# A change to a kernel

A Trainium2 kernel in Tile. Each change is traced through the code before it is run; then its result is given, and at the end why.

## The inputs

From the reference program:

~~~python
D_MODEL = 1024
BATCH = 1
SEQ = 256
DEPTH = 1
CHUNK = 64
RET_HEADS = 4
RET_HEAD_DIM = D_MODEL // 8
RET_WIDTH = RET_HEADS * RET_HEAD_DIM
POOL_WINDOWS = (2, 4, 8, 16)
POOL_GROUPS = len(POOL_WINDOWS)
POOL_GROUP_DIM = D_MODEL // 8
POOL_WIDTH = POOL_GROUPS * POOL_GROUP_DIM
MIX_WIDTH = RET_WIDTH + POOL_WIDTH
IN_WIDTH = 4 * RET_WIDTH + POOL_WIDTH
D_FF = ((8 * D_MODEL // 3 + 127) // 128) * 128
CONV_WIDTH = 3
ROPE_BASE = 10000.0
LN_EPS = 1e-5
RMS_EPS = 1e-6
DEEPNORM_ALPHA = (2.0 * DEPTH) ** 0.25
DEEPNORM_BETA = (8.0 * DEPTH) ** -0.25
Q_BLOCK = 128
HG_HEADS = 8
HG_DK = 128
HG_DV = D_MODEL // HG_HEADS
HG_KW = HG_HEADS * HG_DK
HG_VW = HG_HEADS * HG_DV
FOX_HEADS = 8
FOX_DH = 128
FOX_W = FOX_HEADS * FOX_DH
MEM_LEN = 256
MEM_HEADS = 4
MEM_DH = D_MODEL // MEM_HEADS
D_FF_2 = 2816
N_BRANCH = 2
EPS = 1e-6
IN_SPLITS = [HG_KW, HG_KW, HG_VW, HG_VW, FOX_W, FOX_W, FOX_W, FOX_HEADS, N_BRANCH * D_MODEL]
IN_COLS = sum(IN_SPLITS)
def setup_inputs(seed=0):
    out = dict(first_inputs(seed))
    for name, value in second_inputs(seed + 1).items():
        if name != "x":
            out[name + "_2"] = value
    return out
def setup_inputs(seed=0):
    import zlib
    import numpy as np
    out = dict(_drawn_inputs(seed))
    spreads = {}
    factors = {'conv_b': 8.0, 'b_gate_2': 8.0, 'ffn2_pre_g_2': 3.106, 'ffn2_post_g_2': 4.236}
    for name, (base, spread) in spreads.items():
        noise = np.random.default_rng([zlib.crc32(name.encode()), seed]).standard_normal(out[name].shape)
        drawn = base * np.exp(spread * noise) if base else spread * noise
        out[name] = __import__('jax').numpy.asarray(drawn.astype(out[name].dtype))
    for name, factor in factors.items():
        out[name] = (out[name] * factor).astype(out[name].dtype)
    return out
~~~

## The kernel

This version passes the check below. Parts that the changes do not touch are left out, as marked.

~~~python
from contextlib import ExitStack
import concourse.bass as bass
import concourse.tile as tile
from concourse import mybir
from concourse._compat import with_exitstack
F32 = mybir.dt.float32
F32R = mybir.dt.float32r
U8 = mybir.dt.uint8
AF = mybir.ActivationFunctionType
ALU = mybir.AluOpType
MULT, ADD, SUB, MIN, MAX = ALU.mult, ALU.add, ALU.subtract, ALU.min, ALU.max
D = 1024
T = 256
KD = 8
NFF = 22
LN_EPS = 1e-5
RMS_EPS = 1e-6
ALPHA = 2.0 ** 0.25
RING = 6
RAW = 6
SLOTS = 54
COLS = [
    ("pool_scale", 4), ("ln1_g", 8), ("ln1_b", 8), ("conv_w0", 22), ("conv_w1", 22), ("conv_w2", 22),
    ("conv_b", 22), ("ln2_g", 8), ("ln2_b", 8), ("f1_pre", 8), ("f1_post", 8), ("mix_pre", 8),
    ("lb0", 8), ("lb1", 8), ("hg_g", 8), ("b_gate", 16), ("mix_post", 8), ("mem_pre", 8),
    ("mem_kv", 8), ("mem_post", 8), ("f2_pre", 8), ("f2_post", 8), ("fox_b", 1),
]
COL = {}
_n = 0
for _name, _w in COLS:
    COL[_name] = _n
    _n += _w
NCOL = _n
TAB = [("fmask", 256), ("ident", 128), ("sel", 8)]
TAB1 = [("ropeC", 256), ("ropeS", 256), ("dt", 1024), ("win", 1536)]
TOFF = {}
_n = 0
for _name, _w in TAB:
    TOFF[_name] = (_n, _w)
    _n += _w
NTAB = _n
for _name, _w in TAB1:
# ... lines 43 to 45 left out
LEVELS = (0, 1, 2, 4, 8, 16)
MOFF = [0, 128, 192, 256, 320, 384, 448]
FILL1, FILL2, FILL3, FILL4 = ["k"] * 4, ["k"] * 4, ["v"] * 2, ["v"] * 2
def make_plan():
    plan = []
    cnt = {}
    def add(name, n=1):
        for _ in range(n):
            plan.append((name, cnt.setdefault(name, 0)))
            cnt[name] += 1
    def fill(kinds):
        for k in kinds:
            add("mk") if k == "k" else add("mv", 2)
# ... lines 59 to 81 left out
    add("brb", 8)
    add("gt", 8)
    add("ga", 8)
    add("bra", 8)
    add("wo2", 8)
    fill(FILL4)
    add("mq", 8)
    add("mo", 8)
    for _ in range(NFF):
        add("gate2"), add("up2")
    add("down2", NFF)
    return plan
PLAN = make_plan()
NP = len(PLAN)
class Stream:
    def __init__(self, nc, w, raw_p, ring_p):
        self.nc, self.w, self.raw_p, self.ring_p = nc, w, raw_p, ring_p
        self.raw = {}
        self.parts = {}
        self.n_dma = self.n_hi = self.n_split = self.n_take = self.n_done = 0
    def _dma(self):
        t = self.raw_p.tile([128, 1024], F32, tag="raw", name="raw")
        self.nc.sync.dma_start(out=t, in_=self.w[self.n_dma])
        self.raw[self.n_dma] = t
        self.n_dma += 1
    def _hi(self):
        self.prefetch()
        hi = self.ring_p.tile([128, 1024], F32R, tag="hi", name="whi")
        self.nc.scalar.copy(out=hi, in_=self.raw[self.n_hi])
        self.parts[self.n_hi] = hi
        self.n_hi += 1
    def _lo(self):
        i = self.n_split
        if self.n_hi <= i:
            self._hi()
        lo = self.ring_p.tile([128, 1024], F32R, tag="lo", name="wlo")
        self.nc.vector.tensor_sub(out=lo, in0=self.raw.pop(i), in1=self.parts[i])
        self.parts[i] = (self.parts[i], lo)
        self.n_split += 1
        self.prefetch()
    def prefetch(self):
        while self.n_dma < min(NP, self.n_split + RAW):
            self._dma()
    def take(self, name):
        i = self.n_take
        assert PLAN[i][0] == name, (i, PLAN[i], name)
        while self.n_split <= i:
            self._lo()
        self.n_take += 1
        return self.parts[i]
    def done(self, n=1):
        for _ in range(n):
            del self.parts[self.n_done]
            self.n_done += 1
    def pump(self, lag=1, most=None):
        if most is None:
            most = 1 if self.n_hi - self.n_take >= RING - 2 else 2
        while most and self.n_hi < min(NP, self.n_done - lag + RING):
            self._hi()
            most -= 1
        self.flush(1)
    def flush(self, keep=0):
        while self.n_split < self.n_hi - keep:
            self._lo()
@with_exitstack
def tile_model(ctx: ExitStack, tc: tile.TileContext, w, xT, memT, memt, cols, tabs, masks, wpool, wfb, outT):
    nc = tc.nc
    PE, ACT, DVE = nc.tensor, nc.scalar, nc.vector
    const = ctx.enter_context(tc.tile_pool(name="const", bufs=1))
    raw_p = ctx.enter_context(tc.tile_pool(name="raw", bufs=RAW))
    ring_p = ctx.enter_context(tc.tile_pool(name="ring", bufs=RING))
    act_p = ctx.enter_context(tc.tile_pool(name="act", bufs=SLOTS))
    t1_p = ctx.enter_context(tc.tile_pool(name="t1", bufs=10))
    sm_p = ctx.enter_context(tc.tile_pool(name="sm", bufs=8))
    acc_p = ctx.enter_context(tc.tile_pool(name="acc", bufs=5, space=bass.MemoryType.PSUM))
    att_p = ctx.enter_context(tc.tile_pool(name="att", bufs=2, space=bass.MemoryType.PSUM))
    st_p = ctx.enter_context(tc.tile_pool(name="st", bufs=1, space=bass.MemoryType.PSUM))
    ctx.enter_context(tc.manual_schedule())
    def slot(name, dt=F32, shape=(128, 2, 256)):
        return act_p.tile(list(shape), dt, tag="u2", name=name)
    def t1(name="t1", dt=F32):
        return t1_p.tile([128, 256], dt, tag="t1", name=name)
    def small(name, n=2):
        return sm_p.tile([128, n], F32, tag="sm", name=name)
    def acc():
        return acc_p.tile([128, 512], F32, tag="acc", name="acc")
    def att():
        return att_p.tile([128, 512], F32, tag="att", name="att")
    class Act:
        def __init__(self, name, n, dt=F32, lazy=True):
            self.name, self.dt, self.t = name, dt, [None] * ((n + 1) // 2)
        def __getitem__(self, k):
            if self.t[k // 2] is None:
                self.t[k // 2] = slot(f"{self.name}{k // 2}", self.dt)
            return self.t[k // 2][:, k % 2, :]
        def pair(self, k):
            self[2 * k]
            return self.t[k]
    class HL:
        def __init__(self, name, n):
            self.h, self.l = Act(name + "h", n, F32R), Act(name + "l", n, F32R)
        def __getitem__(self, k):
            return self.h[k], self.l[k]
    c_sb = const.tile([128, NCOL], F32, name="c_sb")
    tab = const.tile([128, NTAB], F32, name="tab")
    mk_sb = const.tile([128, MOFF[-1]], U8, name="mk_sb")
# ... lines 188 to 191 left out
    wfb_sb = const.tile([128, 64], F32, name="wfb_sb")
    ones = const.tile([128, 1], F32, name="ones")
    eps = const.tile([128, 4], F32, name="eps")
    dummy = const.tile([128, 1], F32, name="dummy")
    sel = const.tile([40, 8], F32R, name="sel")
    onerow = const.tile([8, 256], F32, name="onerow")
    lb = const.tile([128, 2, 8], F32, name="lb")
    a_buf = [const.tile([128, 3, 2, 128], F32, name=f"a_buf{i}") for i in range(2)]
    def col(name, i):
        return c_sb[:, COL[name] + i:COL[name] + i + 1]
    def tb(name):
        a, n = TOFF[name]
        return tab[:, a:a + n]
    ident = tb("ident")
    EPS_LN, EPS_RMS, EPS_HALF = eps[:, 0:1], eps[:, 1:2], eps[:, 2:3]
    ws = Stream(nc, w, raw_p, ring_p)
    def mm3(out, wp, ws_, xp, start, stop):
        wh, wl = ws_(wp[0]), ws_(wp[1])
        PE.matmul(out=out, lhsT=wh, rhs=xp[0], start=start, stop=False)
        PE.matmul(out=out, lhsT=wh, rhs=xp[1], start=False, stop=False)
        PE.matmul(out=out, lhsT=wl, rhs=xp[0], start=False, stop=stop)
    def mm3i(out, xp, xs, wp, ws_, start, stop):
        xh, xl = xs(xp[0]), xs(xp[1])
        wh, wl = ws_(wp[0]), ws_(wp[1])
        PE.matmul(out=out, lhsT=xh, rhs=wh, start=start, stop=False)
        PE.matmul(out=out, lhsT=xh, rhs=wl, start=False, stop=False)
        PE.matmul(out=out, lhsT=xl, rhs=wh, start=False, stop=stop)
    def ksl(k):
        return lambda t: t[:, k * 128:(k + 1) * 128]
    def tok(a):
        return slice(a * 128, (a + 1) * 128)
    def project(name, hl, ps=None):
        wp = ws.take(name)
        ps = ps if ps is not None else acc()[:, 0:256]
        for k in range(KD):
            mm3(ps, wp, ksl(k), hl[k], k == 0, k == KD - 1)
        ws.done()
        return ps
    def project_i(name, hl, before_k=None, after=None):
        ps = [acc(), acc()]
        for p in range(4):
            if before_k:
                before_k(2 * p)
                before_k(2 * p + 1)
            wp = ws.take(name)
            for kk in range(2):
# ... lines 238 to 242 left out
            if after:
                after()
            elif not before_k and p < 3:
                step()
        return ps
    def wave(names, hl, before_k=None, order=range(KD), K=KD):
        wps = [ws.take(n) for n in names]
        pss = [acc() for _ in names]
        order = list(order)
        for j, k in enumerate(order):
            if before_k:
                before_k(k)
            for wp, ps in zip(wps, pss):
                mm3(ps[:, 0:256], wp, ksl(k), hl[k], j == 0, j == K - 1)
        ws.done(len(names))
        return [ps[:, 0:256] for ps in pss]
    bg, bg2 = [], []
    def run_bg(q):
        if q:
            g = q.pop(0)
            try:
                next(g)
                q.insert(min(len(q), 1), g)
            except StopIteration:
                pass
    def tick(n=1):
        for q in (bg, bg2):
            for _ in range(n):
                run_bg(q)
    def step(n=1):
        ws.pump()
        tick(n)
    def drain_bg():
        while bg or bg2:
            tick()
    def tok_sum(st, c, parts):
        for a in range(2):
            for j, p in enumerate(parts):
                PE.matmul(out=st[:, c + a:c + a + 1], lhsT=p[:, tok(a)], rhs=ones, start=j == 0,
                          stop=j == len(parts) - 1)
    def bcast(out, v):
        for a in range(2):
            PE.matmul(out=out[:, tok(a)], lhsT=v[:, a:a + 1].to_broadcast([128, 128]), rhs=ident, start=True,
                      stop=True)
    def rstd_tok(st, c, scale, eps_ap, name, n=2):
        r = small(name, n)
        ACT.activation(out=r, in_=st[:, c:c + n], func=AF.Sqrt, scale=scale, bias=eps_ap)
        DVE.reciprocal(out=r, in_=r)
        return r
    class Presum:
        def __init__(self, n, name):
            self.s, self.first, self.pend, self.name = None, None, None, name
        def add(self, a):
            if self.first is None:
                self.first = a
                return
            if self.pend is not None:
                if self.s is None:
                    self.s = t1(self.name)
                    DVE.tensor_add(out=self.s, in0=self.first, in1=self.pend)
                else:
                    DVE.tensor_add(out=self.s, in0=self.s, in1=self.pend)
            self.pend = a
        def parts(self):
            return [self.s, self.pend]
    behind = []
    def catch_up():
        while behind:
            behind.pop(0)()
    def hilo(hl, k, src):
        ACT.copy(out=hl.h[k], in_=src)
        behind.append(lambda: DVE.tensor_sub(out=hl.l[k], in0=src, in1=hl.h[k]))
    def chain(a, b, per):
        ws.flush()
        a(0)
        for k in range(KD):
            if k + 1 < KD:
                a(k + 1)
            b(k)
            ws.flush()
            fill(per)
        fill_rest()
        fill_late()
    memhl = HL("mem", 8)
    mem_k = Act("mk", 8)
    mem_v = [[slot(f"mv{g}", shape=(128, 512)) for g in range(2)] for _ in range(0)]
    mem_vt = {}
    memR = {}
    filler = {"g": None}
    nmk = [0]
    nmv = [0]
    def fill_gen(kinds):
        late = None
        for kind in kinds:
            ps = att()
            if kind == "k":
                f = nmk[0]
                nmk[0] += 1
                wp = ws.take("mk")
                for k in range(KD):
                    mm3(ps[:, 0:256], wp, ksl(k), memhl[k], k == 0, k == KD - 1)
                    if k == 5 and late:
                        late()
                    if k < KD - 1:
                        yield
                ws.done()
                def late(ps=ps, f=f):
                    DVE.tensor_mul(out=mem_k[f], in0=ps[:, 0:256], in1=memR["bc"])
                    ws.pump()
            else:
                c = nmv[0]
                nmv[0] += 1
                wps = [ws.take("mv"), ws.take("mv")]
                mem_vt[c] = slot(f"mv{c}")
                for a in range(2):
                    for k in range(KD):
                        mm3i(ps[:, a * 256:(a + 1) * 256], memhl[k], lambda t: t[:, tok(a)], wps[k // 4],
                             lambda t: t[:, (k % 4) * 256:(k % 4 + 1) * 256], k == 0, k == KD - 1)
                        if a == 0 and k == 5 and late:
                            late()
                        if a == 0 or k < KD - 1:
                            yield
                ws.done(2)
                def late(ps=ps, vt=mem_vt[c]):
                    for b in range(2):
                        ACT.mul(vt[:, b, :], ps[:, b * 256:(b + 1) * 256], memR["tok"][:, b:b + 1])
                    ws.pump(1, 2)
            yield
        filler["late"] = late
    def fill_late():
        f = filler.pop("late", None)
        if f:
            f()
    def fill_start(kinds):
        filler["g"] = fill_gen(kinds)
    def fill(n):
        g = filler["g"]
        while g is not None and n:
            try:
                next(g)
            except StopIteration:
                filler["g"] = g = None
            n -= 1
    def fill_rest():
        fill(10 ** 6)
    x = Act("x", 8)
    for j in range(4):
        nc.scalar.dma_start(out=x.pair(j), in_=xT[:, j * 512:(j + 1) * 512])
    ws.prefetch()
    nc.gpsimd.dma_start(out=c_sb, in_=cols)
    nc.gpsimd.dma_start(out=rope_sb, in_=tabs[:, NTAB:NTAB + 512])
    for i in range(2):
        nc.gpsimd.dma_start(out=dt_sb[i], in_=tabs[:, NTAB + 512 * (i + 1):NTAB + 512 * (i + 2)])
    for i in range(3):
        nc.gpsimd.dma_start(out=win_sb[i], in_=tabs[:, NTAB + 512 * (i + 3):NTAB + 512 * (i + 4)])
    nc.gpsimd.dma_start(out=tab, in_=tabs[:, 0:NTAB])
# ... lines 399 to 405 left out
    for i in range(2):
        nc.gpsimd.memset(a_buf[i], 0.0)
    def preload(func):
        ACT.activation(out=dummy, in_=ones, func=func)
    warm = const.tile([128, 512], F32R, name="warm")
    DVE.memset(warm.bitcast(F32), 0.0)
# ... lines 412 to 415 left out
    def x_parts(k):
        if k % 2 == 0:
            j = k // 2
            ACT.copy(out=hl.h.pair(j), in_=x.pair(j))
            DVE.tensor_sub(out=hl.l.pair(j), in0=x.pair(j), in1=hl.h.pair(j))
    def after_p():
        ws.pump()
    pps = project_i("p", hl, before_k=x_parts, after=after_p)
    p_sb = [slot(f"p{a}", shape=(128, 512)) for a in range(2)]
    for a in range(2):
        ACT.copy(out=p_sb[a], in_=pps[a])
    ws.pump()
    vps = project_i("v", hl)
    v_sb = [slot(f"v{a}", shape=(128, 512)) for a in range(2)]
    for a in range(2):
        ACT.copy(out=v_sb[a], in_=vps[a])
    ws.pump()
    mixin = HL("mix", 8)
    ret = Act("ret", 4)
# ... lines 435 to 437 left out
    def rope(ps, out):
        sw = slot("sw")
        for p0, p1 in ((0, 64), (64, 0)):
            ACT.copy(out=sw[p0:p0 + 64], in_=ps[p1:p1 + 64])
        cs, sn = (rope_sb[:, i:i + 1, :].to_broadcast([128, 2, 256]) for i in range(2))
        DVE.tensor_mul(out=out, in0=ps, in1=cs)
        DVE.tensor_mul(out=sw, in0=sw, in1=sn)
        DVE.tensor_add(out=out, in0=out, in1=sw)
    def retention(h, qk):
# ... lines 447 to 451 left out
        DVE.tensor_mul(out=s[:, 0:256], in0=sc[:, 0:256], in1=dt)
        DVE.tensor_mul(out=s[:, 256:384], in0=sc[:, 256:384], in1=dt[:, 0:128])
# ... lines 454 to 457 left out
        PE.matmul(out=o[:, 128:256], lhsT=v_sb[1][:, hs], rhs=s[:, 256:384], start=False, stop=True)
        ACT.copy(out=ret[h], in_=o[:, 0:256])
        sq = t1("rsq")
        ACT.square(out=sq, in_=o[:, 0:256])
        yield
        st = st_p.tile([128, 512], F32, tag="st", name="st")
# ... lines 464 to 466 left out
        st = st_p.tile([128, 512], F32, tag="st", name="st")
        bcast(st[:, 256:512], r)
        DVE.tensor_mul(out=ret[h], in0=ret[h], in1=st[:, 256:512])
# ... lines 470 to 478 left out
    nc.gpsimd.tensor_copy(out=mk_sb, in_=mkf[:, 0:MOFF[-1]])
    nc.gpsimd.dma_start(out=wfb_sb, in_=wfb)
    def mem_prep():
        ss = small("mss", 4)
        for k in range(8):
            g = col("mem_kv", k)
            ACT.mul(memhl.h[k], mem_in[k], g)
            if k % 2:
                j = k // 2
                ACT.activation(out=mem_tok[j], in_=mem_tok[j], func=AF.Square, accum_out=ss[:, j:j + 1])
                yield
            DVE.scalar_tensor_tensor(out=memhl.l[k], in0=mem_in[k], scalar=g, in1=memhl.h[k], op0=MULT, op1=SUB)
        r = const.tile([128, 2], F32, name="memRt")
        DVE.tensor_add(out=r, in0=ss[:, 0:4:2], in1=ss[:, 1:4:2])
        ACT.activation(out=r, in_=r, func=AF.Sqrt, scale=1.0 / D, bias=EPS_RMS)
        DVE.reciprocal(out=r, in_=r)
        yield
        st = st_p.tile([128, 512], F32, tag="st", name="st")
        bcast(st[:, 256:512], r)
        rb = const.tile([128, 256], F32, name="memRb")
        ACT.copy(out=rb, in_=st[:, 256:512])
        memR["tok"], memR["bc"] = r, rb
    pooled = Act("pooled", 4)
    def pool_group(gi):
# ... lines 503 to 508 left out
        PE.matmul(out=o[:, 128:256], lhsT=p_sb[1][:, gs], rhs=wn[2], start=False, stop=True)
        ACT.copy(out=pooled[gi], in_=o[:, 0:256])
        yield
        y = att()
# ... lines 513 to 515 left out
        DVE.scalar_tensor_tensor(out=mixin.l[4 + gi], in0=y[:, 0:256], scalar=sc, in1=mixin.h[4 + gi],
                                 op0=MULT, op1=SUB)
    for gi in range(4):
        bg2.append(pool_group(gi))
    bg2.append(mem_prep())
    for h in range(4):
        qk = slot(f"qk{h}")
        ps = acc()
        for i, n in enumerate(("q", "k")):
            project(n, hl, ps[:, i * 256:(i + 1) * 256])
            if i == 0:
                step()
        rope(ps.rearrange("p (i t) -> p i t", i=2), qk)
        step()
        bg.append(retention(h, qk))
    gps = [acc(), acc()]
    for h in range(4):
        project("g", hl, gps[h // 2][:, (h % 2) * 256:(h % 2 + 1) * 256])
        step(2)
    drain_bg()
    preload(AF.Silu)
    for j in range(2):
        ACT.activation(out=sg.pair(j), in_=gps[j].rearrange("p (h t) -> p h t", h=2), func=AF.Silu)
    for j in range(2):
        DVE.tensor_mul(out=ret.pair(j), in0=ret.pair(j), in1=sg.pair(j))
        ACT.copy(out=mixin.h.pair(j), in_=ret.pair(j))
        DVE.tensor_sub(out=mixin.l.pair(j), in0=ret.pair(j), in1=mixin.h.pair(j))
    class LnSums:
        def __init__(self):
            self.z = Act("z", 8)
            self.s, self.q = Presum(8, "lns"), Presum(8, "lnq")
        def evac(self, f, ps):
            z = self.z[f]
            DVE.scalar_tensor_tensor(out=z, in0=x[f], scalar=ALPHA, in1=ps, op0=MULT, op1=ADD)
            sq = t1("lsq")
            ACT.square(out=sq, in_=z)
            self.s.add(z)
            self.q.add(sq)
        def finish(self, f1, f2):
            fill(f1)
            st = st_p.tile([128, 512], F32, tag="st", name="st")
            tok_sum(st, 0, self.s.parts())
            tok_sum(st, 2, self.q.parts())
            m = small("lnm")
            v = small("lnv")
# ... lines 561 to 564 left out
            DVE.tensor_scalar_max(out=v, in0=v, scalar1=0.0)
            ACT.activation(out=r[:, 0:2], in_=v, func=AF.Sqrt, scale=1.0, bias=EPS_LN)
            DVE.reciprocal(out=r[:, 0:2], in_=r[:, 0:2])
            DVE.scalar_tensor_tensor(out=r[:, 2:4], in0=m, scalar=-1.0, in1=r[:, 0:2], op0=MULT, op1=MULT)
            fill(f2)
            st2 = st_p.tile([128, 512], F32, tag="st", name="st")
# ... lines 571 to 573 left out
        def norm(self, k):
            z = self.z[k]
            DVE.tensor_mul(out=z, in0=z, in1=self.st[:, 0:256])
            DVE.tensor_add(out=z, in0=z, in1=self.st[:, 256:512])
        def affine(self, k, xk, g, b):
            ACT.activation(out=xk, in_=self.z[k], func=AF.Identity, scale=col(g, k), bias=col(b, k))
    ln = LnSums()
    pss = wave(["wo1"] * 4, mixin, order=[4, 5, 6, 7, 0, 1, 2, 3])
    for f in range(4):
        ln.evac(f, pss[f])
        step()
    for f in range(4, 8):
        ln.evac(f, project("wo1", mixin))
        if f < 7:
            step()
    drain_bg()
    preload(AF.Sqrt)
    fill_start(FILL1)
    ln.finish(5, 9)
    preload(AF.Silu)
    x1 = Act("x1", 8)
    hl = HL("h", 8)
    def ln1_k(k):
        ln.affine(k, x1[k], "ln1_g", "ln1_b")
        ACT.copy(out=hl.h[k], in_=x1[k])
        DVE.tensor_sub(out=hl.l[k], in0=x1[k], in1=hl.h[k])
    hid = HL("hid0", NFF)
    def conv_gate(f, pg):
        h = t1("ch")
        ACT.activation(out=h, in_=pg, func=AF.Identity, scale=col("conv_w2", f), bias=col("conv_b", f))
        catch_up()
        DVE.scalar_tensor_tensor(out=h[:, 1:256], in0=pg[:, 0:255], scalar=col("conv_w1", f), in1=h[:, 1:256],
                                 op0=MULT, op1=ADD)
        DVE.scalar_tensor_tensor(out=h[:, 2:256], in0=pg[:, 0:254], scalar=col("conv_w0", f), in1=h[:, 2:256],
                                 op0=MULT, op1=ADD)
        ACT.activation(out=h, in_=h, func=AF.Silu)
        return h
    def conv_val(f, h, pv):
        DVE.tensor_mul(out=h, in0=h, in1=pv)
        hilo(hid, f, h)
        ws.pump()
    chain(ln.norm, ln1_k, 3)
    pss = wave(["gate0", "val0"] * 2, hl)
# ... lines 617 to 623 left out
    def down(name, hid, evac):
# ... lines 625 to 627 left out
        for f in range(8):
            ps = acc()
            for k in range(NFF):
# ... lines 631 to 635 left out
                if n % 8 == 0:
                    ws.done()
                    if n < 176:
                        ws.pump()
            evac(f, ps[:, 0:256])
            if f == 1:
                preload(AF.Sqrt)
    lb_t = [small(f"lb{i}", 8) for i in range(3)]
    def lb_make():
        l0, l1 = c_sb[:, COL["lb0"]:COL["lb0"] + 8], c_sb[:, COL["lb1"]:COL["lb1"] + 8]
        m, e0, e1 = lb_t
        DVE.tensor_max(m, l0, l1)
        DVE.tensor_sub(out=e0, in0=l0, in1=m)
        DVE.tensor_sub(out=e1, in0=l1, in1=m)
        ACT.activation(out=e0, in_=e0, func=AF.Exp)
        ACT.activation(out=e1, in_=e1, func=AF.Exp)
        DVE.tensor_add(out=m, in0=e0, in1=e1)
        DVE.reciprocal(out=m, in_=m)
        DVE.tensor_mul(out=lb[:, 0, :], in0=e0, in1=m)
        DVE.tensor_scalar(out=lb[:, 1, :], in0=lb[:, 0, :], scalar1=-1.0, scalar2=1.0, op0=MULT, op1=ADD)
# ... lines 656 to 658 left out
    class Rms:
        def __init__(self, name, n=8):
            self.p = Presum(n, name)
        def add_sq(self, src):
            sq = t1("sq")
            ACT.square(out=sq, in_=src)
            self.p.add(sq)
        def stage1(self, scale=1.0 / D, e=None):
            self.st = st_p.tile([128, 512], F32, tag="st", name="st")
            tok_sum(self.st, 0, self.p.parts())
            self.r = rstd_tok(self.st, 0, scale, EPS_RMS if e is None else e, "rstd")
        def stage2(self):
            bcast(self.st[:, 256:512], self.r)
            self.bc = self.st[:, 256:512]
        def to_sbuf(self):
            b = t1_p.tile([128, 256], F32, tag="rbc", name="rbc", bufs=2)
            ACT.copy(out=b, in_=self.bc)
            self.bc = b
    class Post:
        def __init__(self):
            self.f = Act("f", 8)
            self.rms = Rms("pf")
        def evac(self, f, ps):
            ACT.copy(out=self.f[f], in_=ps)
            self.rms.add_sq(ps)
        def finish(self, half, f1, f2):
            fill(f1)
            if half:
                self.rms.stage1(4.0 / D, EPS_HALF)
            else:
                self.rms.stage1()
            fill(f2)
            self.rms.stage2()
        def apply(self, k, g):
            f = self.f[k]
            DVE.tensor_mul(out=f, in0=f, in1=self.rms.bc)
            DVE.scalar_tensor_tensor(out=x[k], in0=f, scalar=col(g, k), in1=x[k], op0=MULT, op1=ADD)
    class Pre:
        def __init__(self, g):
            self.g, self.hl, self.rms = g, HL("h", 8), Rms("px")
        def make(self, k):
            g = col(self.g, k)
            ACT.mul(self.hl.h[k], x[k], g)
            DVE.scalar_tensor_tensor(out=self.hl.l[k], in0=x[k], scalar=g, in1=self.hl.h[k], op0=MULT, op1=SUB)
            self.rms.add_sq(x[k])
        def in_wave(self, k):
            if k == 6:
                self.rms.stage1()
    def swiglu(names, pre):
        hid = HL("hid", NFF)
        gate, up, dn = names
        def gate_evac(pg):
            catch_up()
            g = t1("sw_g")
            DVE.tensor_mul(out=g, in0=pg, in1=pre.rms.bc)
            ACT.activation(out=g, in_=g, func=AF.Silu)
            return g
        def up_evac(f, g, pu):
            u = t1("sw_u")
            DVE.tensor_mul(out=u, in0=pu, in1=pre.rms.bc)
            DVE.tensor_mul(out=u, in0=u, in1=g)
            hilo(hid, f, u)
            ws.pump()
        pss = wave([gate, up] * 2, pre.hl, before_k=pre.in_wave)
        pre.rms.stage2()
        preload(AF.Silu)
        pre.rms.to_sbuf()
        pg = project(gate, pre.hl)
        for f in range(2):
            g = gate_evac(pss[2 * f])
            ws.pump(1, 1)
            up_evac(f, g, pss[2 * f + 1])
        g = gate_evac(pg)
        ws.pump()
        up_evac(2, g, project(up, pre.hl))
        for f in range(3, NFF):
            g = gate_evac(project(gate, pre.hl))
            ws.pump()
            up_evac(f, g, project(up, pre.hl))
        post = Post()
        down(dn, hid, post.evac)
# ... lines 740 to 744 left out
    def ln2_k(k):
        ln.affine(k, x2[k], "ln2_g", "ln2_b")
        pre.make(k)
# ... lines 748 to 755 left out
    oa = Act("oa", 8)
    oa_rms = Presum(8, "poa")
    i_sb = {}
    hg_done = []
    def hgrn(hp, qa, ka, fa):
        A = a_buf[hp % 2]
# ... lines 762 to 764 left out
        def odd(v, m):
            return v.rearrange("p n (j two c) -> p n j two c", two=2, c=m)[:, :, :, 1, :]
        def level_mm(m):
            n = 64 if m else 128
            s = att()[:, 0:4 * n].rearrange("p (g c) -> p g c", c=n)
            for t in range(2):
                for h in range(2):
                    q = qa[:, h:h + 1, tok(t)]
                    PE.matmul(out=s[:, 2 * t + h, :], lhsT=ka[:, h, tok(t)], rhs=odd(q, m)[:, 0] if m else q[:, 0],
                              start=True, stop=True)
            return s
        Ad = A[:, 0:2].rearrange("p t h c -> p (t h) c")
        def merge(s, m):
            li = LEVELS.index(m)
            mk = mk_sb[:, MOFF[li]:MOFF[li + 1]].unsqueeze(1).to_broadcast([128, 4, MOFF[li + 1] - MOFF[li]])
            if m == 0:
                DVE.copy_predicated(Ad, mk, s)
            else:
                DVE.copy_predicated(odd(Ad, m), mk.rearrange("p n (j c) -> p n j c", c=m),
                                    s.rearrange("p n (j c) -> p n j c", c=m))
        s = level_mm(0)
        merge(s, 0)
        DVE.tensor_mul(out=qa, in0=qa, in1=fa)
        yield
        for m in (1, 2, 4, 8, 16, 32, 64):
# ... lines 790 to 792 left out
            else:
                for j, b in enumerate(range(0, 128, 2 * m)):
                    ACT.copy(out=Ad[b:b + m, :, b + m:b + 2 * m], in_=s[b:b + m, :, j * m:(j + 1) * m])
            tv = Tm.rearrange("p (j two) -> p j two", two=2)
            qv = qa.rearrange("p h (j two m) -> p (h j) two m", two=2, m=m)
# ... lines 798 to 812 left out
        for h in range(2):
            PE.matmul(out=s[:, h * 128:(h + 1) * 128], lhsT=ka[:, h, 0:128], rhs=qa[:, h, 128:256], start=True,
                      stop=True)
        ACT.copy(out=A[:, 2], in_=s[:, 0:256].rearrange("p (h c) -> p h c", h=2))
        yield
        o = att()
# ... lines 819 to 823 left out
        ov = o.rearrange("p (h t) -> p h t", h=2)
        ACT.copy(out=oa.pair(hp), in_=ov)
        for h in range(2):
            sq = t1("osq")
            ACT.square(out=sq, in_=ov[:, h, :])
            oa_rms.add(sq)
        hg_done.append(hp)
    ips = project_i("ia", hl, after=ws.pump, before_k=pre.in_wave)
    pre.rms.stage2()
    preload(AF.Sigmoid)
    pre.rms.to_sbuf()
    def i_evac(g, ips):
        i_sb[g] = [slot(f"i{g}{a}", shape=(128, 512)) for a in range(2)]
        for a in range(2):
            ACT.mul(i_sb[g][a], ips[a], pre.rms.r[:, a:a + 1])
    hn = HL("hn", 8)
    hn_k = [0]
    def hn_make():
        if hn_k[0] == 0:
            i_evac(0, ips)
        for k in range(hn_k[0], hn_k[0] + 2):
            z = t1("hz")
            DVE.scalar_tensor_tensor(out=z, in0=x[k], scalar=col("mix_pre", k), in1=pre.rms.bc, op0=MULT, op1=MULT)
            catch_up()
            hilo(hn, k, z)
        hn_k[0] += 2
        ws.pump()
    i_evac(1, project_i("ia", hl, after=hn_make))
    catch_up()
    hl = hn
    credit = {"h": 0.0}
    def mix_step(rate=0.65):
        ws.pump()
        credit["h"] += rate
        if credit["h"] >= 1.0:
            credit["h"] -= 1.0
            run_bg(bg)
        run_bg(bg2)
    for hp in range(4):
        qa, ka, fa = slot("qa"), slot("ka"), slot("fa")
        for h in range(2):
            hd = 2 * hp + h
            ps = project("fa", hl)
            z = t1("fz")
            ACT.activation(out=z, in_=ps, func=AF.Sigmoid)
            ACT.activation(out=fa[:, h, :], in_=z, func=AF.Identity, scale=lb[:, 1, hd:hd + 1],
                           bias=lb[:, 0, hd:hd + 1])
            ACT.activation(out=ka[:, h, :], in_=fa[:, h, :], func=AF.Identity, scale=-1.0, bias=1.0)
            mix_step()
            ps = project("qa", hl)
            z = t1("qz")
            ACT.activation(out=z, in_=ps, func=AF.Sigmoid)
            DVE.tensor_mul(out=qa[:, h, :], in0=ps, in1=z)
            mix_step()
        bg.append(hgrn(hp, qa, ka, fa))
    wfb_h = const.tile([128, 64], F32R, name="wfb_h")
    wfb_l = const.tile([128, 64], F32R, name="wfb_l")
    chl = const.tile([40, 256], F32R, name="chl")
    DVE.memset(chl.bitcast(F32), 0.0)
    ACT.copy(out=wfb_h, in_=wfb_sb)
    DVE.tensor_sub(out=wfb_l, in0=wfb_sb, in1=wfb_h)
    ACT.copy(out=sel, in_=tb("sel")[0:40, :])
    fps = acc()
    for k in range(KD):
        mm3(fps[0:8, 0:256], (wfb_h, wfb_l), lambda t: t[:, k * 8:(k + 1) * 8], hl[k], k == 0, k == KD - 1)
    def fox_c():
        z, nz, e = t1("cz"), t1("cn"), t1("ce")
        z, nz, e = z[0:8, :], nz[0:8, :], e[0:8, :]
        DVE.tensor_scalar_add(out=z, in0=fps[0:8, 0:256], scalar1=c_sb[0:8, COL["fox_b"]:COL["fox_b"] + 1])
        DVE.scalar_tensor_tensor(out=nz, in0=z, scalar=-1.0, in1=z, op0=MULT, op1=MIN)
        ACT.activation(out=e, in_=nz, func=AF.Exp)
        ACT.activation(out=e, in_=e, func=AF.Ln, bias=1.0)
        yield
        DVE.scalar_tensor_tensor(out=z, in0=z, scalar=0.0, in1=e, op0=MIN, op1=SUB)
        DVE.tensor_tensor_scan(nz, onerow, z, 0.0, op0=MULT, op1=ADD)
        ACT.copy(out=chl[0:8, :], in_=nz)
        DVE.tensor_sub(out=chl[32:40, :], in0=nz, in1=chl[0:8, :])
    ob = HL("ob", 8)
    vb_sb = {}
    def fox(h, qk):
        vb = vb_sb[h // 4]
        hs = slice((h % 4) * 128, (h % 4 + 1) * 128)
# ... lines 906 to 914 left out
        DVE.tensor_tensor_reduce(out=p[:, 0:128], in0=sc[:, 0:128], in1=fm[:, 128:256], scale=1.0, scalar=3e38,
                                 op0=ADD, op1=MIN, accum_out=mn[:, 0:1])
        DVE.tensor_tensor_reduce(out=p[:, 128:384], in0=sc[:, 256:512], in1=fm, scale=1.0, scalar=3e38,
                                 op0=ADD, op1=MIN, accum_out=mn[:, 1:2])
        yield
        ACT.activation(out=p[:, 0:128], in_=p[:, 0:128], func=AF.Exp, scale=-1.0, bias=mn[:, 0:1],
                       accum_out=sm[:, 0:1])
        ACT.activation(out=p[:, 128:384], in_=p[:, 128:384], func=AF.Exp, scale=-1.0, bias=mn[:, 1:2],
                       accum_out=sm[:, 1:2])
        DVE.reciprocal(out=sm, in_=sm)
        DVE.tensor_scalar_mul(out=p[:, 0:128], in0=p[:, 0:128], scalar1=sm[:, 0:1])
        DVE.tensor_scalar_mul(out=p[:, 128:384], in0=p[:, 128:384], scalar1=sm[:, 1:2])
# ... lines 927 to 930 left out
        pT = slot("fpT", shape=(128, 512))
        ACT.copy(out=pT[:, 0:384], in_=pt[:, 0:384])
        yield
        o = att()
        PE.matmul(out=o[:, 0:256], lhsT=vb[0][:, hs], rhs=pT[:, 0:256], start=True, stop=False)
        PE.matmul(out=o[:, 128:256], lhsT=vb[1][:, hs], rhs=pT[:, 256:384], start=False, stop=True)
        ACT.copy(out=ob.h[h], in_=o[:, 0:256])
        yield
        DVE.tensor_sub(out=ob.l[h], in0=o[:, 0:256], in1=ob.h[h])
    bg2.append(fox_c())
    nscale = -1.0 / float(128) ** 0.5
    for g in range(2):
        vps = project_i("vb", hl, after=mix_step)
        vb_sb[g] = [slot(f"vb{g}{a}", shape=(128, 512)) for a in range(2)]
        for a in range(2):
            ACT.copy(out=vb_sb[g][a], in_=vps[a])
        for h in range(4 * g, 4 * g + 4):
            qkh = slot("fqk")
            ps = project("kb", hl)
            ACT.copy(out=qkh[:, 1, :], in_=ps)
            mix_step()
            ps = project("qb", hl)
            ACT.mul(qkh[:, 0, :], ps, nscale)
            mix_step()
            bg2.append(fox(h, qkh))
    gates = Act("gates", 8)
    raw = []
    for f in range(8):
        ps = project("gt", hl)
        if bg2 or raw and f < 2:
            ACT.activation(out=gates[f], in_=ps, func=AF.Identity, bias=col("b_gate", f))
            raw.append(f)
        else:
            ACT.activation(out=gates[f], in_=ps, func=AF.Sigmoid, bias=col("b_gate", f))
        mix_step()
    while bg2:
        run_bg(bg2)
    yb = Act("yb", 8)
    for f in range(8):
        ACT.copy(out=yb[f], in_=project("brb", ob))
        mix_step()
    for f in raw:
        ACT.activation(out=gates[f], in_=gates[f], func=AF.Sigmoid)
    for f in range(8):
        ps = project("gt", hl)
        z = t1("gz")
        ACT.activation(out=z, in_=ps, func=AF.Sigmoid, bias=col("b_gate", 8 + f))
        DVE.tensor_mul(out=yb[f], in0=yb[f], in1=z)
        mix_step()
    u = HL("u", 8)
    sgs = Act("sgs", 8)
    def u_make(h):
        catch_up()
        DVE.scalar_tensor_tensor(out=sgs[h], in0=oa[h], scalar=col("hg_g", h), in1=sgs[h], op0=MULT, op1=MULT)
        hilo(u, h, sgs[h])
    n_u = 0
    for h in range(8):
        ps = project("ga", hl)
        z = t1("gz")
        ACT.activation(out=z, in_=ps, func=AF.Sigmoid)
        DVE.tensor_mul(out=sgs[h], in0=ps, in1=z)
        mix_step(1.0)
        while n_u < h and n_u // 2 in hg_done and n_u < h:
            u_make(n_u)
            n_u += 1
    drain_bg()
    for h in range(n_u, 8):
        u_make(h)
    catch_up()
    y = HL("y", 8)
    orms = Rms("x")
    orms.p = oa_rms
    def y_evac(f, pa):
        DVE.tensor_mul(out=gates[f], in0=gates[f], in1=orms.bc)
        DVE.tensor_mul(out=gates[f], in0=pa, in1=gates[f])
        DVE.tensor_add(out=gates[f], in0=gates[f], in1=yb[f])
        catch_up()
        hilo(y, f, gates[f])
    def o_rms(k):
        if k == 4:
            preload(AF.Sqrt)
            orms.stage1()
        if k == 7:
            orms.stage2()
            orms.to_sbuf()
    pss = wave(["bra"] * 4, u, before_k=o_rms)
    ws.pump()
    ps4 = project("bra", u)
    for f in range(4):
        y_evac(f, pss[f])
        ws.pump(1, 1)
    y_evac(4, ps4)
    ws.pump()
    for f in range(5, 8):
        y_evac(f, project("bra", u))
        ws.pump()
    catch_up()
    preload(AF.Sqrt)
    post = Post()
    pss = wave(["wo2"] * 4, y)
    for f in range(4):
        post.evac(f, pss[f])
        ws.pump()
    for f in range(4, 8):
        post.evac(f, project("wo2", y))
        if f < 7:
            ws.pump()
    fill_start(FILL4)
    post.finish(False, 5, 5)
    pre = Pre("mem_pre")
    chain(lambda k: post.apply(k, "mix_post"), pre.make, 4)
    mq = Act("mq", 8)
    mo_in = HL("moi", 8)
    att_done = []
    def mem_att(h):
        sc = att()
        for a in range(2):
            for e in range(2):
                PE.matmul(out=sc[:, a * 256:(a + 1) * 256], lhsT=mq[2 * h + e][:, tok(a)], rhs=mem_k[2 * h + e],
                          start=e == 0, stop=e == 1)
        p = slot("mp")
        mn, sm = small("mmn"), small("msm")
        DVE.tensor_reduce(out=mn, in_=sc.rearrange("p (a s) -> p a s", a=2), axis=mybir.AxisListType.X, op=MIN)
        for a in range(2):
            ACT.activation(out=p[:, a, :], in_=sc[:, a * 256:(a + 1) * 256], func=AF.Exp, scale=-1.0,
                           bias=mn[:, a:a + 1], accum_out=sm[:, a:a + 1])
        DVE.reciprocal(out=sm, in_=sm)
# ... lines 1058 to 1064 left out
        pT = slot("mpT")
        ACT.copy(out=pT, in_=pt.rearrange("p (s t) -> p s t", s=2))
        yield
        o = att()
# ... lines 1069 to 1072 left out
        ov = o.rearrange("p (e t) -> p e t", e=2)
        ACT.copy(out=mo_in.h.pair(h), in_=ov)
        DVE.tensor_sub(out=mo_in.l.pair(h), in0=ov, in1=mo_in.h.pair(h))
        att_done.append(h)
    pss = wave(["mq"] * 4, pre.hl, before_k=pre.in_wave)
    pre.rms.stage2()
    preload(AF.Exp)
    pre.rms.to_sbuf()
    R = pre.rms.bc
    ps4 = project("mq", pre.hl)
    def mq_evac(f, ps):
        DVE.scalar_tensor_tensor(out=mq[f], in0=ps, scalar=-1.0 / 16.0, in1=R, op0=MULT, op1=MULT)
    for f in range(4):
        mq_evac(f, pss[f])
        if f % 2:
            bg.append(mem_att(f // 2))
    tick(2)
    ws.pump(1, 1)
    mq_evac(4, ps4)
    for f in range(5, 8):
        mq_evac(f, project("mq", pre.hl))
        if f % 2:
            bg.append(mem_att(f // 2))
        ws.pump()
        tick(2)
    def mo_k(k):
        if k in (2, 4, 6):
            tick(2)
        while k // 2 not in att_done:
            tick()
    post = Post()
    pss = wave(["mo"] * 4, mo_in, before_k=mo_k)
    preload(AF.Sqrt)
    for f in range(4):
        post.evac(f, pss[f])
        ws.pump()
    for f in range(4, 8):
        post.evac(f, project("mo", mo_in))
        if f < 7:
            ws.pump()
    post.finish(False, 0, 0)
    pre = Pre("f2_pre")
# ... lines 1115 to 1117 left out
    for k in range(8):
        post2.apply(k, "f2_post")
        if k % 2:
            nc.sync.dma_start(out=outT[:, (k - 1) * 256:(k + 1) * 256], in_=x.pair(k // 2))
def _tables():
    import numpy as np
    tabs = np.zeros((128, NTAB1), np.float32)
    def put(name, v):
        a, n = TOFF[name]
        tabs[:v.shape[0], a:a + n] = v
# ... lines 1128 to 1138 left out
        same = (j // 64) == (i // 64)
# ... lines 1140 to 1164 left out
def _pieces(inputs):
    import numpy as np
    def ii(a):
        K, F = a.shape
        v = a.reshape(K // 128, 128, F // 128, 128).transpose(2, 0, 1, 3).reshape(-1, 8, 128, 128)
        return v.transpose(0, 2, 1, 3).reshape(-1, 128, 1024)
    def tokens(a, n):
        K, F = a.shape
        per = 1024 // n
        v = a.reshape(K // 128 // per, per, 128, F // n, n).transpose(3, 0, 2, 1, 4)
        return v.reshape(-1, 128, 1024)
# ... lines 1176 to 1191 left out
    p["gt"] = ii(w2[:, 7 * c + 8:])
    p["bra"], p["brb"], p["wo2"] = ii(a["w_branch_a_2"][0]), ii(a["w_branch_b_2"][0]), ii(a["w_out_2"][0])
    p["mq"], p["mo"] = ii(a["w_mq_2"][0]), ii(a["w_mo_2"][0])
    wkv = a["w_mkv_2"][0]
    p["mk"], p["mv"] = ii(wkv[:, :c]), tokens(wkv[:, c:], 256)
    out = np.empty((NP, 128, 1024), np.float32)
    for i, (name, n) in enumerate(PLAN):
        out[i] = p[name][n]
    wfb = w2[:, 7 * c:7 * c + 8].reshape(8, 128, 8).transpose(1, 0, 2).reshape(128, 64)
    return out, wfb
def kernel(**inputs):
# ... lines 1203 to 1209 left out
    def feat(t):
        return t.reshape(T, 8, 128).transpose(2, 1, 0).reshape(128, 2048)
# ... lines 1212 to 1236 left out
    args = [nc.dram_tensor(k, v.shape, mybir.dt.from_np(v.dtype), kind="ExternalInput").ap() for k, v in arrays.items()]
    args.append(nc.dram_tensor("out_0_dram", (128, 2048), F32, kind="ExternalOutput").ap())
# ... lines 1239 to 1244 left out
~~~

## The check

Each version is built for the chip and then run in the instruction-level simulator with its race detector on. The run must end, and the outputs must be finite and agree with the reference within bounds. A version can fail by a data race, a semaphore race, a deadlock, NaN or inf, wrong values, a read of memory that it has not written, or a refusal by the build. The simulator fills memory that was never written with NaN and refuses most reads of bytes that still belong to an earlier tile. Tile gives a tile its slot at its first write; tiles of one tag take their slots in the order in which the code first writes them, while other ready work may be reordered; a deadlock over slots is found when the kernel is built. The race detector takes semaphore waits and drains, with what follows from them, as order. Queue order serves between TensorE's matmuls and transposes, except in the row-tile case below; on another engine it does not order a compute instruction's write after an earlier compute instruction's read, whatever the distance. It also counts as data races, when nothing orders them, two engines on one PSUM bank and 32-partition quadrant, reads included; two matmuls from different row tiles of one tiling mode into one bank and quadrant; and two Pool instructions in which different Q7 cores both read or both write the same 16 partitions, the cores being counted from each operand's start partition. A wait on an engine's compute instruction covers its earlier compute instructions. Most reads of SBUF or PSUM bytes last written under another tensor's name are refused, padding included.

## Change 1, to the kernel above

~~~diff
--- before.py
+++ after.py
@@ -16,9 +16,9 @@
 LN_EPS = 1e-5
 RMS_EPS = 1e-6
 ALPHA = 2.0 ** 0.25
-RING = 6
-RAW = 6
-SLOTS = 54
+RING = 9
+RAW = 11
+SLOTS = 50
 COLS = [
     ("pool_scale", 4), ("ln1_g", 8), ("ln1_b", 8), ("conv_w0", 22), ("conv_w1", 22), ("conv_w2", 22),
     ("conv_b", 22), ("ln2_g", 8), ("ln2_b", 8), ("f1_pre", 8), ("f1_post", 8), ("mix_pre", 8),
@@ -100,27 +100,26 @@
         self.parts = {}
         self.n_dma = self.n_hi = self.n_split = self.n_take = self.n_done = 0
     def _dma(self):
-        t = self.raw_p.tile([128, 1024], F32, tag="raw", name="raw")
-        self.nc.sync.dma_start(out=t, in_=self.w[self.n_dma])
+        t = self.raw_p.tile([128, 1024], F32R, tag="raw", name="raw")
+        self.nc.sync.dma_start(out=t.bitcast(F32), in_=self.w[self.n_dma])
         self.raw[self.n_dma] = t
         self.n_dma += 1
     def _hi(self):
         self.prefetch()
         hi = self.ring_p.tile([128, 1024], F32R, tag="hi", name="whi")
-        self.nc.scalar.copy(out=hi, in_=self.raw[self.n_hi])
+        self.nc.scalar.copy(out=hi, in_=self.raw[self.n_hi].bitcast(F32))
         self.parts[self.n_hi] = hi
         self.n_hi += 1
     def _lo(self):
         i = self.n_split
         if self.n_hi <= i:
             self._hi()
-        lo = self.ring_p.tile([128, 1024], F32R, tag="lo", name="wlo")
-        self.nc.vector.tensor_sub(out=lo, in0=self.raw.pop(i), in1=self.parts[i])
+        lo = self.raw.pop(i)
+        self.nc.vector.tensor_sub(out=lo, in0=lo.bitcast(F32), in1=self.parts[i])
         self.parts[i] = (self.parts[i], lo)
         self.n_split += 1
-        self.prefetch()
     def prefetch(self):
-        while self.n_dma < min(NP, self.n_split + RAW):
+        while self.n_dma < min(NP, self.n_done + RAW):
             self._dma()
     def take(self, name):
         i = self.n_take
@@ -133,6 +132,7 @@
         for _ in range(n):
             del self.parts[self.n_done]
             self.n_done += 1
+        self.prefetch()
     def pump(self, lag=1, most=None):
         if most is None:
             most = 1 if self.n_hi - self.n_take >= RING - 2 else 2
~~~

### Trace

1. Hunks in order.
- Constants: `RING` 6→9, `RAW` 6→11, `SLOTS` 54→50. Touches tags "raw", "hi", "u2".
- `_dma`: the raw tile becomes F32R, filled through `t.bitcast(F32)`.
- `_hi`: reads the raw tile through a bitcast.
- `_lo`: tag "lo" disappears, the subtraction is in place in the raw tile, and its trailing `prefetch` goes.
- `prefetch`: bound moves from `n_split + RAW` to `n_done + RAW`.
- `done`: ends with `prefetch`.
No PSUM tag changes.

2. Space per partition. A raw, hi or lo tile is 1024*4 = 4096 B; a "u2" tile is 2*256*4 = 2048 B. Before: 6*4096 + 12*4096 + 54*2048 = 184320 B. After: 11*4096 + 9*4096 + 50*2048 = 184320 B. The sum is unchanged, so space closes in bytes.

3. Dtypes. The DMA destination is viewed as F32 and the source is F32, so there is no cast on the SP queue. ScalarE copies F32 to F32R, and VectorE writes F32R from F32 minus F32R. Is an F32 writer under an F32R matmul operand refused? `chl` and `warm` are F32R tiles with an F32 memset through the same bitcast. Here VectorE rewrites every element as F32R before the matmul, all 1024 columns. No refusal follows from a printed line.

4. In-place subtraction. `tensor_sub(out=lo, in0=lo.bitcast(F32), in1=self.parts[i])` has identical input and output addresses. The Trainium skill's vector page gives `tensor_tensor` no two-port mode, so each element is read ahead of its own write. ScalarE's read of raw must precede this write: `in1` is the hi tile that the ScalarE copy produces, so the wait on that copy covers its read too. Both inputs start at partition 0. Value: raw − hi, as before.

5. Raw ring, first trips. `ws.prefetch()` with n_done = 0 issues DMAs 0..10 into 11 slots. `pump` allows n_hi < 0 − 1 + 9 = 8, so `raw[7]` exists. After the first `done`, n_done = 1 and DMA 11 takes the slot of piece 0, whose lo matmuls have been traced. Middle: a wave takes n_done..n_done+3 and needs only `raw[n_done+3]`; the pump limit n_done+7 is below n_done+10. Last: `min(NP, ...)` stops it. Could `done` precede a last reader? In `project`, `wave` and `fill_gen` it stands after the matmuls; in `down` it comes at n % 8 == 0, with part of the loop left out. The hi ring reuses piece i−9, already done. No cycle shows here.

6. The question left is "u2": 50 slots where there were 54. A tile holds its slot from first write to last traced access, so live tiles are counted in code order. Early phases: during `swiglu("f1")`, x 4, `hid` 11+11, pre.hl 8, memhl 8, mem_k 4 make 46. The first gate phase: x1 4, hid 22, hl 8, memhl 8, mem_k 2, total 44. These fit.

7. Mixing phase, base. x: 4. `hn`: 8, needed by "gt" and "ga". memhl: 8, needed by FILL4 after wo2. mem_k: 4 (eight features, from FILL1 and FILL2). FILL3's two `mv` tiles: 2; its start line is left out, but FILL4 comes last and FILL3 must be earlier. Base: 26.

8. Which hgrn generators are still live? Each holds qa, ka, fa (3 slots), and `i_sb[1]` serves the last two (2 slots). `mix_step` adds 0.65 per call; the numbers of calls are 16 in the hp loop, 4+8 and 4+8 in the two fox groups (if `after` runs on each of four trips, as printed), and 8 in the first "gt" loop: 48. That gives floor(31.2) = 31 turns, 2 of them spent on an empty queue, so 29. The generator's yields are partly left out. The printed ones are one after level 0 and one after the `A[:, 2]` copy; with one per level (seven levels) there are about 10 turns each, 40 in all. `run_bg` reinserts at position 1, so two generators alternate. After 29 turns pairs 0 and 1 are finished and pairs 2 and 3 are both open: 6 slots plus `i_sb[1]` 2, and `oa` 2.

9. End of fox. `while bg2: run_bg(bg2)` advances only bg2, so pairs 2 and 3 stay open. At this point gates are all written: 4. When `ob.l` gets its last pair at fox(6)'s tail, `ob` holds 8. `vb_sb[1]` is still read by fox(7): 2. fox(7) holds its `p` or `pT`: 1. Sum: 26 + 2 + 6 + 2 + 4 + 8 + 2 + 1 = 51.

10. Second place: the loop `ACT.copy(out=yb[f], in_=project("brb", ob))`. Every project reads all of `ob`, so its 8 slots live to f = 7. vb and pT are gone. At f = 4, `yb` takes its third slot: 26 + 2 + 6 + 2 + 4 + 8 + 3 = 51. At f = 6 it takes a fourth: 52, call 54 having given floor(35.1) − 2 = 33 turns, fewer than pair 2 needs under alternation (about 37). If fa of pair 2 is already dead, 51 remains.

11. Consistency with the passing code: 51 or 52 fits under 54 and exceeds 50. Correction to the strength of this: fewer yields than one per level would let pair 2 finish earlier, trading 3 slots for one of `oa`, giving 50 at f = 6, which just fits. But `while n_u < h and n_u // 2 in hg_done` and the final `drain_bg()` suggest generators still running through "ga", which speaks for ten turns or more.

12. What happens on excess? The write of `yb[4]` or the last `ob.l` pair waits for a slot whose holder is released only by a later instruction, for instance the remaining "brb" matmuls or later hgrn turns. Those stand behind it in code order under `manual_schedule`. This is a cycle over slots.

13. Weighing. The stream rewrite traces clean: the in-place write, the ring bound and the space all close. The slot reduction does not close: the count reaches 51 to 52 against 50, resting in part on left-out yields. The forecast is a slot deadlock found at build, with a pass possible if the hidden generators are shorter.

Verdict before the run: it deadlocks (chance of passing: 38 in 100).

### Result

The version deadlocked.

~~~text
DeadlockException: Deadlock detected!
Tile raw_8473 (needed by I-8474, InstDMACopy from kernel.py::104) is waiting for a slot of tag 'raw' (without tag= or offset=, a tile's tag is its name) of pool 'raw' (bufs=11); all of that tag's slots are held by raw_7933, raw_7970, raw_8017, raw_8063, raw_8105, raw_8148, raw_8185, raw_8226, raw_8273, raw_8314, raw_8360.
Tile fpT_8440 (needed by I-8441, InstTensorCopy from kernel.py::932) is waiting for a slot of tag 'u2' of pool 'act' (bufs=50); all of that tag's slots are held by gates0_8065, gates1_8150, gates2_8228, gates3_8316, hnh0_6386, hnh1_6413, hnh2_6440, hnh3_6467, hnl0_6390, hnl1_6417, hnl2_6444, hnl3_6471, i10_6477, i11_6478, ka_6783, ka_6937, memh0_759, memh1_766, memh2_813, memh3_820, meml0_761, meml1_768, meml2_815, meml3_822, mk0_1286, mk1_1400, mk2_3708, mk3_3838, mv0_6082, mv1_6163, oa0_7568, oa1_7981, obh0_7530, obh1_7906, obh2_8333, obh3_8427, obl0_7598, obl1_7990, obl2_8380, obl3_8434, qa [cut]
If the tiles on a line above must be live at the same time, raise bufs= for their tag or give some of them another tag.
  line 1239, in kernel: with _tile.TileContext(nc) as tc:
~~~

## Trying a fix

Step 9 found it: `fpT_8440` needs a 51st slot while all 50 are held. The holder list is cut. `raw_8473` likely queues behind that stall. A repair must restore 54 slots within 184320 B, so both rings shrink by one but stay deeper than six.

~~~diff
--- before.py
+++ after.py
@@ -17,7 +17,7 @@
 RMS_EPS = 1e-6
 ALPHA = 2.0 ** 0.25
-RING = 9
-RAW = 11
-SLOTS = 50
+RING = 8
+RAW = 10
+SLOTS = 54
 COLS = [
     ("pool_scale", 4), ("ln1_g", 8), ("ln1_b", 8), ("conv_w0", 22), ("conv_w1", 22), ("conv_w2", 22),
~~~

The "u2" tag regains the 54 slots with which the earlier version passed, and its first writes and last uses keep their order. Space is 10*4096 + 8*4096 + 54*2048 = 184320 B, as before. The hi copies reach at most piece n_done+6 under `pump`, while the raw ring holds up to n_done+9. The risk is a second fault in the in-place stream, such as a raw cycle or a dtype refusal, that the first deadlock hid. Chance of passing: 88 in 100.

The patched version was refused by the build.

~~~text
DOES NOT COMPILE: [INTERNAL_ERROR] [NCC_INLA001] Unhandled exception with message: === BIR verification failed ===
Reason: Instruction output is consumed by FP32r matmult I-175 but is not rounded to FP32r
Instruction: I-112
Opcode: DMACopy
Instruction Source: (DMACopy: I-112)Source Kernel "kernel:"File "kernel.py",line 104
Output index: 0
Argument AP:
Access Pattern: [[1024,128],[1,1024]]
Offset: 0
Memory Location: {raw_111}@SB<0,31744>(128x4096)#Internal DebugInfo: <raw_111||[128, 1024]>
[cut]
~~~

### A second try, on top of the first

The slot deadlock is gone; the first try's counts were right and exposed a second fault. The BIR verifier refuses I-112, the DMACopy of `_dma`, because its output `raw_111` is consumed by FP32r matmult I-175 without rounding. The change made that tile both the F32 landing place and the in-place `lo` operand. Step 3 assumed that the later F32R write cured this; the DMA's write still counts. A rounding DMA is a cast, which the Trainium skill's page on DMA bandwidth and descriptors leaves to GpSimd. The repair needs another tile for `lo`, but no separate ring: it can take a slot of tag "raw", whose raw tile is freed once subtracted. Stopping DMAs at n_done + RAW - 1 leaves the one slot that the subtraction needs.

~~~diff
--- before.py
+++ after.py
@@ -101,6 +101,6 @@
         self.n_dma = self.n_hi = self.n_split = self.n_take = self.n_done = 0
     def _dma(self):
-        t = self.raw_p.tile([128, 1024], F32R, tag="raw", name="raw")
-        self.nc.sync.dma_start(out=t.bitcast(F32), in_=self.w[self.n_dma])
+        t = self.raw_p.tile([128, 1024], F32, tag="raw", name="raw")
+        self.nc.sync.dma_start(out=t, in_=self.w[self.n_dma])
         self.raw[self.n_dma] = t
         self.n_dma += 1
@@ -108,5 +108,5 @@
         self.prefetch()
         hi = self.ring_p.tile([128, 1024], F32R, tag="hi", name="whi")
-        self.nc.scalar.copy(out=hi, in_=self.raw[self.n_hi].bitcast(F32))
+        self.nc.scalar.copy(out=hi, in_=self.raw[self.n_hi])
         self.parts[self.n_hi] = hi
         self.n_hi += 1
@@ -115,10 +115,10 @@
         if self.n_hi <= i:
             self._hi()
-        lo = self.raw.pop(i)
-        self.nc.vector.tensor_sub(out=lo, in0=lo.bitcast(F32), in1=self.parts[i])
+        lo = self.raw_p.tile([128, 1024], F32R, tag="raw", name="wlo")
+        self.nc.vector.tensor_sub(out=lo, in0=self.raw.pop(i), in1=self.parts[i])
         self.parts[i] = (self.parts[i], lo)
         self.n_split += 1
     def prefetch(self):
-        while self.n_dma < min(NP, self.n_done + RAW):
+        while self.n_dma < min(NP, self.n_done + RAW - 1):
             self._dma()
     def take(self, name):
~~~

No DMA-written tile feeds an F32R matmul any more; tag "u2" already mixes F32 and F32R tiles. At most 9 pieces are live as raw or lo, and the subtraction adds a tenth briefly, which 10 slots hold. Space stays 184320 B. Pieces through n_done+8 are loaded, beyond the hi limit n_done+6. The new risk is a slot cycle if a left-out line calls `done` before a last matmul. Chance of passing: 88 in 100.

The patched version passed the check.

The pass confirms that both faults are gone for the check: `lo` in its own F32R tile ends the refusal, and 54 slots end the deadlock. It was not run on a chip. It is a cure. The first try's hunks ran alone and were refused; the second try's never ran without them. The first try's "must restore 54 slots" claims too much: the message shows that a 51st was needed. It gives up the cut in `SLOTS`, the in-place write, one hi slot and two pieces of load bound. The separate lo ring stays gone. That `raw_8473` queued behind the other stall was not shown separately.

## Why change 1 failed

Two rules decide the case. A tile waits for a free slot of its tag, and when no holder can be released until the waiting tile has its slot, that is a deadlock over slots, found at build; the check and the first message give this. The message shows 50 tiles held and a 51st waiting. The kernel before the change had 54 slots and passed; its peak is not printed.

The second fault was hidden because the first stopped the build earlier. The verifier refuses an FP32r matmul operand whose tile a DMA filled from a kernel input without rounding, even where VectorE has since rewritten all of it; the second message gives this for `raw_111`. It does not say the same of every F32 writer: `warm` and `chl` are F32R tiles with an F32 memset and passed. Before the change, the DMA filled an F32 tile and VectorE wrote the F32R operand `lo` into another tile.

On a chip. The build stops while the instructions are being ordered, so no program exists and nothing reaches a chip.

The trace in hindsight. The forecast was right. Step 9 decided it, reaching 51 at head 7's tile against 50.

Step 3, "No refusal follows from a printed line", drew the wrong conclusion: the comparison with `chl` and `warm` covers a memset, not a DMA. Step 13, "The stream rewrite traces clean", is false for the same reason.

Step 8, "Each holds qa, ka, fa (3 slots)", is likely false at the stall: the uncut names look sorted and begin with gates, without any fa. Without the 2 fa slots step 9's itemised sum is 49, and two holders in the cut part are unaccounted for, so its total agrees by a partly wrong list.

Step 12, "The write of `yb[4]` or the last `ob.l` pair waits", is false: `obl3_8434` already holds a slot and the waiter is `fpT_8440`.

Steps 8 to 11 rested on unseen yields of `hgrn`; two ka and both i1 tiles held fit pairs 2 and 3 being open. `yb` is not reached. Step 5's "No cycle shows here" is not refuted: the patched version kept the bound at n_done, one piece short of its slots, and built.

To carry over. When a shared tag's `bufs` is cut to pay for another ring, count the tiles alive where background generators overlap the main line, down to the last generator's temporary, and compare with the new number. When a tile is reused in place as an F32R matmul operand, check its first writer too: a plain F32 DMA from a kernel input into it is refused.
